# A change to a kernel

A Trainium2 kernel in raw Bass. Each change is traced through the code before it is run; then its result is given, and at the end why.

## The inputs

From the reference program:

~~~python
D_MODEL = 1024
BATCH = 1
SEQ = 128
DEPTH = 2
DEC_BATCH = 1
DEC_SEQ = 256
PAST_LEN = 128
GRID_W = 64
A_HEADS = 4
A_DH = 64
A_DV = 128
B_HEADS = 8
B_DH = 64
NA_ROWS = 8
NA_COLS = 16
C_HEADS = 4
C_DK = 64
C_DV = 128
RET_CHUNK = 128
N_BRANCH = 3
N_EXPERTS = 16
EXPERT_FF = 1024
EC_FACTOR = 2
ROPE_BASE = 10000.0
EPS = 1e-6
Q_BLOCK = 128
NEG_INF = -1e30
A_QK = A_HEADS * 2 * A_DH
A_V = A_HEADS * A_DV
B_W = B_HEADS * B_DH
C_QK = C_HEADS * C_DK
C_V = C_HEADS * C_DV
D_IN = 2 * A_QK + A_V + 3 * B_W + 2 * C_QK + 2 * C_V + N_BRANCH * D_MODEL
kernel_name = 'hybrid_diffusion_trunk_step'
~~~

The reference program's inputs, by name, type and shape:

~~~text
x_prompt: float32 [1, 128, 1024]
x_sample: float32 [1, 256, 1024]
cache_a_k: float32 [1, 2, 128, 4, 2, 64]
cache_a_v: float32 [1, 2, 128, 4, 128]
cache_b_k: float32 [1, 2, 128, 8, 64]
cache_b_v: float32 [1, 2, 128, 8, 64]
state_c_fwd: float32 [1, 2, 4, 64, 128]
state_c_bwd: float32 [1, 2, 4, 64, 128]
c: float32 [1, 1024]
c_ctx: float32 [1024]
w_mod: float32 [2, 1024, 6144]
b_mod: float32 [2, 6144]
norm_mix: float32 [2, 1024]
norm_ffn: float32 [2, 1024]
w_in: float32 [2, 1024, 7680]
diff_lambda: float32 [2, 4, 64]
diff_norm: float32 [2, 512]
na_rpb: float32 [2, 8, 15, 31]
ret_decay: float32 [2, 2, 4]
ret_norm: float32 [2, 512]
w_proj_a: float32 [2, 512, 1024]
w_proj_b: float32 [2, 512, 1024]
w_proj_c: float32 [2, 512, 1024]
w_out: float32 [2, 1024, 1024]
w_router: float32 [2, 1024, 16]
w_exp_gate: float32 [2, 16, 1024, 1024]
w_exp_up: float32 [2, 16, 1024, 1024]
w_exp_down: float32 [2, 16, 1024, 1024]
norm_final: float32 [1024]
~~~

## The kernel

This version passes the check below. Parts that the changes do not touch are left out, as marked.

~~~python
import math
from contextlib import ExitStack
import numpy as np
import concourse.bass as bass
from concourse import mybir
F32 = mybir.dt.float32
ALU = mybir.AluOpType
ACT = mybir.ActivationFunctionType
AX_X = mybir.AxisListType.X
P = 128
D = 1024
KD = D // P
NBLK = 3
T = NBLK * P
CTX = slice(0, P)
LAT = slice(P, T)
DEPTH = 2
GRID_W = 64
HEADS_A = 4
HEADS_B = 8
HEADS_C = 4
RPB_ROWS, RPB_COLS = 15, 31
NE = 16
CAP_CTX = 2 * P // NE
CAP_LAT = 2 * (T - P) // NE
HALF = P // 2
QUAD = 4
QUADS = NE // QUAD
SLOTS = 32
ROWS = CAP_LAT + CAP_CTX
EPS = 1e-6
SCALE = 64 ** -0.5
NEG = -1e30
SLAB = 512
# ... lines 35 to 42 stand in the diff
for _name, _width in (("ident", P), ("ones", P), ("eps", 1), ("one", 1), ("rot", P), ("cos", 2 * P), ("sin", 2 * P),
                      ("below", P), ("above", P), ("is_below", P), ("is_above", P),
                      ("since", P), ("until", P), ("k_until", 1), ("k_since", 1),
                      ("slot", SLOTS), ("window", GRID_W), ("gather_experts", NE)):
# ... lines 47 to 91 left out
    layer = np.zeros((DEPTH, 2), np.float32)
    for l in range(DEPTH):
        lam_init = 0.8 - 0.6 * math.exp(-0.3 * l)
        layer[l] = lam_init, 1.0 - lam_init
    return t, layer
def build(nc, x_in, cvec, cache_kT, cache_v, state_in_dram, w_mod, layer_vectors, layer_scalars,
# ... lines 98 to 102 left out
    with ctx:
# ... lines 104 to 109 left out
        modT_all = sb("modT", [P, DEPTH, 48, 2])
        mod_columns = sb("mod_columns", [P, 12 * 32])
        scale_mix_all = sb("scale_mix", [P, DEPTH, KD, 2])
# ... lines 113 to 115 left out
        square_mem = sb("square", [P, T + SLAB])
        square = square_mem[:, 0:2 * T].rearrange("p (u t) -> p u t", u=2)
        rs = sb("rs", [P, T])
        tmp = sb("tmp", [P, 2, T])
# ... lines 120 to 124 left out
        probsT = wide_cols[:, KD * T + 2048 + 4 * T:KD * T + 2048 + 8 * T].rearrange("p (a b t) -> p a b t", a=2, b=2)
# ... lines 126 to 147 left out
        def c_(name):
            a, b = CONST_AT[name]
            return const[:, a:b]
        ident = c_("ident")
        ones = c_("ones")
# ... lines 153 to 155 left out
        v_rows = dense[:, 24 * T:24 * T + 9 * SLAB].rearrange("p (m b e) -> p m b e", m=3, b=NBLK)
# ... lines 157 to 161 left out
        bias = [bias0, bias1]
# ... lines 163 to 166 left out
        kc_cols = kcT[:].rearrange("p c t -> p (c t)")
# ... lines 168 to 172 left out
        sum_sq = tmp[:, 0, :]
        h_rows = hT[:].rearrange("p k t -> p (k t)").rearrange("p (b d) -> p b d", b=NBLK)
# ... lines 175 to 187 left out
        xgT_by_slot = xgT[:, 0:KD * QUAD * ROWS].rearrange("p (k s) -> p k s", s=ROWS)
        assert 4096 + KD * QUAD * ROWS + 16 == DENSE - 8192
        pick = tmp[:, 0, :].rearrange("p (b e s) -> p b e s", b=NBLK, e=QUAD)
# ... lines 191 to 200 left out
        left = square[:, 0, :]
        chosen = square[:, 1, :]
        place = tmp[:, 0, :]
        psum = ctx.enter_context(nc.psum_tensor("psum", [P, 8, SLAB], F32))
        Z = [0, 1]
        S = [2, 3]
# ... lines 207 to 213 stand in the diff
            counts.append((s, per_layer))
            return s
        counts = []
        def from_layer(layer):
            def at(s, n):
                return layer * [k for other, k in counts if other is s][0] + n
            return at
        slab_in = [sem(f"slab_in{i}") for i in range(RING)]
        slab_rest = [sem(f"slab_rest{i}") for i in range(RING)]
        expert_in = [sem(f"expert_in{i}") for i in range(EXPERT_BUFFERS)]
        chain_in = [sem(f"chain_in{i}") for i in range(CHAIN_MODS)]
# ... lines 225 to 227 left out
        const_in_sb = sem("const_in_sb")
# ... lines 229 to 235 left out
        z_read = sem("z_read")
# ... lines 237 to 255 left out
        nsum = sem("nsum", 2)
        rs_ready = sem("rs_ready", 2)
        mod1_ready = sem("mod1_ready", 1)
# ... lines 259 to 266 stand in the diff
        v_stored = sem("v_stored", 32)
        bias_ready = sem("bias_ready", 2)
        s_full = sem("s_full", 24)
# ... lines 270 to 313 left out
        hr_tr = sem("hr_tr", 2 * NBLK)
        hr_ev = sem("hr_ev", 2 * NBLK)
        rows_zero = sem("rows_zero", 3)
# ... lines 317 to 325 stand in the diff
        pgT_read = sem("pgT_read", QUADS)
        gate_h = sem("gate_h", 2 * NE)
        up_h = sem("up_h", 2 * NE)
        silu_ready = sem("silu_ready", NE)
        hid_ready = sem("hid_ready", NE)
        down_full = sem("down_full", 2 * NE)
        down_act = sem("down_act", NE)
        down_dve = sem("down_dve", NE)
        sc_full = sem("sc_full", KD * QUADS)
        sc_read = sem("sc_read", KD * QUADS)
        V, A_, G, M = nc.vector, nc.scalar, nc.gpsimd, nc.tensor
        def chain(eng, s):
# ... lines 338 to 344 left out
        def transpose(out, in_):
            n = in_.shape[0]
            return M.matmul(out, in_, ident[0:n, 0:n], start=True, stop=True, is_transpose=True)
        UNITS = 12
        A_STEPS = UNITS + 2
        Z_FIRST = 11
# ... lines 351 to 353 left out
                    + [(5, j, "rows") for j in range(NBLK)]
                    + [(6, j, "T") for j in range(4)] + [(7, j, "rows") for j in range(NBLK)]
                    + [(8, j, "T") for j in range(4)])
# ... lines 357 to 376 stand in the diff
            for n in range(1, len(m)):
                steps += [("modT",) + m[n - 1], ("mod",) + m[n]]
            return steps + [("modT",) + m[-1]]
        CHAIN_FILL = [chain_fill(l) for l in range(DEPTH)]
        FILL = [x for l in range(DEPTH) for x in START_FILL[l] + [("z", l, g) for g in range(Z_FIRST)]
                + [y for step in A_FILL[l] + B_FILL[l] for y in step] + CHAIN_FILL[l]]
# ... lines 383 to 395 stand in the diff
                 + [x for b in range(3) for x in (("w_in", 9 + 2 * b), ("branch", b), ("w_in", 10 + 2 * b))] + [("w_out", 0), ("w_out", 1)]
                 for l in range(DEPTH)]
        def landed(l, n):
            before = sum(len([m for m in range(len(SLABS[k])) if m % RING == n % RING]) for k in range(l))
            return 16 * (before + n // RING + 1)
# ... lines 401 to 451 left out
        with nc.Block() as block:
            @block.sync
            def _(sp):
                def load_slab(layer, n):
                    to, of = slab_into(layer, n), slab_source(layer, n)
                    half = to.shape[1] // 2
# ... lines 458 to 466 left out
                for layer in range(DEPTH):
# ... lines 468 to 472 left out
                    EARLY = 3
                    def buffer_free(i):
# ... lines 475 to 483 left out
                        else:
                            wait_slab_free(sp, layer, SLABS[layer].index(FREED_LAST[(3, 5, 6, 7).index(i)]))
                    first_w_in = len(START_MODS[layer])
                    early_at = [SLABS[layer].index(x) for x in (("w_in", 13), ("branch", 2), ("w_in", 14))]
                    for n in range(first_w_in if layer == 0 else 0, len(SLABS[layer])):
                        if n == (first_w_in + 1 if layer == 0 else RING):
                            if layer == 0:
                                sp.dma_start(const[:, CONST_HEAD:], const_in[:, CONST_HEAD:]).then_inc(const_in_sb, 16)
                                sp.dma_start(final_gain[:], norm_final).then_inc(const_in_sb, 16)
                            else:
                                sp.wait_ge(chunk_ready, layer)
                                sp.wait_ge(sc_full, layer * KD * QUADS)
                            sp.dma_start(layer_rows[:], bass.AP(layer_scalars.tensor, layer_scalars.offset + layer * 266, [[0, P], [1, 266]])).then_inc(small_in, 16)
                            sp.dma_start(kcT[:], cache_kT[layer]).then_inc(keys_in, 16)
                        if n == first_w_in + 3:
# ... lines 499 to 501 left out
                            for b in range(2):
                                sp.dma_start(bias[b], rpb_bias[layer, b]).then_inc(bias_in, 16)
                        if n in early_at:
                            buffer_free(early_at.index(n))
                            load_expert(early_at.index(n))
                        if n >= RING:
                            wait_slab_free(sp, layer, n - RING)
                        else:
                            signal, count = expert_used(layer - 1, last_in_buffer(ring_position(layer - 1, n % RING)))
                            sp.wait_ge(signal, count)
                        load_slab(layer, n)
# ... lines 513 to 519 stand in the diff
                        elif i < EXPERT_BUFFERS:
                            buffer_free(i)
                        else:
                            signal, count = expert_used(layer, i - EXPERT_BUFFERS)
# ... lines 524 to 532 left out
            def _(pool):
                link = chain(pool, pool_link)
                pool.wait_ge(const_in_sb, 32)
                for layer in range(DEPTH):
# ... lines 537 to 543 left out
                    for b in bias:
                        rows = b.rearrange("p h (r c) -> p (h r) c", c=GRID_W)
                        G.tensor_tensor(rows, rows, c_("window").unsqueeze(1).to_broadcast([P, 32, GRID_W]), ALU.add).then_inc(bias_ready, 1)
# ... lines 547 to 552 left out
                    G.memset(xgT[:, KD * QUAD * ROWS:KD * QUAD * ROWS + 16], 0.0).then_inc(rows_zero, 1)
            @block.tensor
            def _(pe):
                pe.wait_ge(c_ready, 1)
# ... lines 557 to 573 stand in the diff
                    def mod_slab(l, j):
                        f = f_of("mod", l, j)
                        if (l, j) in CHAIN[layer]:
                            c = CHAIN[layer].index((l, j))
                            pe.wait_ge(chain_in[c], 16 * (layer + 1))
# ... lines 579 to 585 stand in the diff
                            for q in range(4):
                                k = 4 * half + q
                                last = M.matmul(psum[32 * q:32 * q + 32, bank, :], silu_c[:, k, :], w[:, k, :],
                                                start=half == 0, stop=half == 1)
                        last.then_inc(z_full, 1)
                    def mod_transposed(l, j):
# ... lines 592 to 598 stand in the diff
                        n = SLABS[l].index(("w_in", slab))
                        f = f_of("z", l, g)
                        if j == 0:
                            first_half_here(n)
                        bank = bank_free(f)
                        cols = slice(j * P, (j + 1) * P)
                        for k in range(KD):
# ... lines 606 to 611 left out
                            else:
                                last = M.matmul(psum[:, bank, :], hT[:, k, cols], ring[:, n % RING, k, :], start=k == 0, stop=k == KD - 1)
                        last.then_inc(z_full, 1)
                    def a_norm(l, t):
                        f = f_of("norm", l, t)
                        pe.wait_ge(a_sq, at(a_sq, t + 1))
                        M.matmul(psum[:, bank_free(f), 0:T], ones, square[:, t % 2, :], start=True, stop=True).then_inc(z_full, 1)
# ... lines 619 to 624 stand in the diff
                        M.matmul(psum[:, S[c % 2], 0:2 * P], c_("rot"), zT[:, ROTATED[c], LAT], start=True, stop=True).then_inc(rot_full, 1)
                    def fill(step):
                        for kind, l, i in step:
# ... lines 628 to 640 stand in the diff
                            rotated(g - 2)
                    pe.wait_ge(keys_in, at(keys_in, 16))
                    pe.wait_ge(rope_done, at(rope_done, 8))
                    pe.wait_ge(values_in, at(values_in, 16))
                    def scores(n):
                        mixer, u = divmod(n, UNITS)
# ... lines 647 to 659 left out
                    def probs_transposed(n):
                        mixer, u = divmod(n, UNITS)
# ... lines 662 to 671 left out
                    def values(n):
                        mixer, u = divmod(n, UNITS)
# ... lines 674 to 738 left out
                    def c_att(h):
                        c, i = divmod(h, 2)
                        part = slice(64 * i, 64 * i + 64)
# ... lines 742 to 747 left out
                    def c_out(h):
                        c, i = divmod(h, 2)
                        part = slice(64 * i, 64 * i + 64)
# ... lines 751 to 829 left out
                    pe.wait_ge(z_read, f_of(*CHAIN_FILL[layer][2]) + 1)
# ... lines 831 to 841 left out
                    for b in range(NBLK):
                        last = transpose(psum[:, TR[0], b * NE:(b + 1) * NE], place[0:NE, b * P:(b + 1) * P])
                    last.then_inc(slots_tr, 1)
                    pe.wait_ge(hr_ev, at(hr_ev, 2 * NBLK))
                    def gather(quad):
# ... lines 847 to 869 stand in the diff
                                    last = M.matmul(psum[HALF * half:HALF * (half + 1), bank, :], lhsT(k),
                                                    w[:, kk, half * SLAB:(half + 1) * SLAB], start=k == 0, stop=k == KD - 1)
                            last.then_inc(signal, 1)
                    def gathered_chunk(expert):
                        def chunk(k):
                            at = (k * QUAD + expert % QUAD) * ROWS
# ... lines 876 to 884 stand in the diff
                    def up_product(expert):
                        if expert >= 1:
                            pe.wait_ge(hid_ready, at(hid_ready, expert))
                        product(expert, 2, S[1], up_h, gathered_chunk(expert))
                    def hidden_transposed(expert):
                        pe.wait_ge(hid_ready, at(hid_ready, expert + 1))
                        if expert >= 1:
                            pe.wait_ge(ht_read, at(ht_read, expert))
# ... lines 893 to 895 left out
                    def down_product(expert):
                        pe.wait_ge(ht_read, at(ht_read, expert + 1))
                        if expert >= 1:
                            pe.wait_ge(down_act, at(down_act, expert))
                            pe.wait_ge(down_dve, at(down_dve, expert))
                        product(expert, 4, TR[1], down_full, lambda k: hidT[:, k % 4, k // 4, :])
                    def picks_transposed(quad):
                        pe.wait_ge(pick_g_ready, at(pick_g_ready, quad + 1))
                        if quad >= 1:
                            pe.wait_ge(sc_read, at(sc_read, KD * quad))
# ... lines 906 to 908 left out
                    def scatter(quad):
                        pe.wait_ge(down_act, at(down_act, QUAD * (quad + 1)))
                        pe.wait_ge(down_dve, at(down_dve, QUAD * (quad + 1)))
# ... lines 912 to 918 stand in the diff
                            if n >= 4:
                                pe.wait_ge(sc_read, at(sc_read, KD * quad + n - 3))
                            cols = slice((n % 4) * P, (n % 4 + 1) * P)
                            M.matmul(psum[:, SC[n % 4], CTX], out_ctx[n // 4][:, cols], pick_gT[:, CTX], start=True, stop=True)
                            M.matmul(psum[:, SC[n % 4], LAT], out_lat[n // 4][:, cols], pick_gT[:, LAT], start=True, stop=True).then_inc(sc_full, 1)
# ... lines 924 to 929 left out
                    for e in range(NE):
# ... lines 931 to 942 left out
                        if e + 1 < NE:
                            up_product(e + 1)
# ... lines 945 to 953 stand in the diff
                def squares(layer, mixer):
                    at = from_layer(layer)
                    first = mixer * KD
                    for k in range(KD):
                        if mixer:
                            sc.wait_ge(w_read, at(w_read, k + 1))
                        elif layer:
                            sc.wait_ge(sc_read, at(sc_read, 0) - KD + k + 1)
                        if first + k >= 2:
                            sc.wait_ge(sq_used, at(sq_used, first + k - 1))
                        A_.activation(square[:, k % 2, :], xT[:, k, :], ACT.Square).then_inc(sq_ready, 1)
# ... lines 965 to 970 left out
                for layer in range(DEPTH):
                    at = from_layer(layer)
                    modT, scale_mix, scale_ffn = modT_all[:, layer], scale_mix_all[:, layer], scale_ffn_all[:, layer]
                    def inverse_rms(bank, n):
                        sc.wait_ge(nsum, at(nsum, n))
                        link(A_.activation(rs[:], psum[:, bank, 0:T], ACT.Ln, scale=1.0 / D, bias=c_("eps")))
                        A_.activation(rs[:], rs[:], ACT.Exp, scale=-0.5).then_inc(rs_ready, 1)
                    def modulate(mixer, scale, shift):
                        for k in range(KD):
                            if k not in DVE_MODULATES[mixer]:
                                sc.wait_ge(norm_mul, at(norm_mul, mixer * KD + k + 1))
                                for g, cols in enumerate((CTX, LAT)):
                                    last = A_.activation(hT[:, k, cols], hT[:, k, cols], ACT.Identity,
                                                         bias=modT[:, shift + k, g:g + 1], scale=scale[:, k, g:g + 1])
                                last.then_inc(h_act, 1)
                    def read_mod(l, j):
                        f = f_of("mod", l, j)
# ... lines 988 to 999 stand in the diff
                        f = f_of("z", l, g)
# ... lines 1001 to 1007 stand in the diff
                            A_.activation(zT[:, chunk, :], psum[:, Z[f % 2], 0:T], ACT.Copy, scale=s).then_inc(z_read, 1)
                    def read_norm(l, t):
                        f = f_of("norm", l, t)
# ... lines 1011 to 1013 left out
                        A_.activation(tmp[:, t % 2, :], psum[:, Z[f % 2], 0:T], ACT.Ln, scale=1.0 / P, bias=c_("eps")).then_inc(z_read, 1)
                        sc.wait_ge(z_read, f + 1)
                        A_.activation(tmp[:, t % 2, :], tmp[:, t % 2, :], ACT.Exp, scale=-0.5).then_inc(nrs, 1)
                    def read(step):
                        for kind, l, i in step:
# ... lines 1019 to 1029 stand in the diff
                    A_.activation(lamb[:, 2:4], lamb[:, 0:2], ACT.Exp).then_inc(lam_exp, 1)
                    sc.wait_ge(abs_ready, at(abs_ready, 1))
                    link(A_.activation(decay_t[:, 1], decay_t[:, 0], ACT.Exp, scale=-1.0))
                    A_.activation(decay_t[:, 2], decay_t[:, 1], ACT.Ln, bias=c_("one")).then_inc(ln_ready, 1)
# ... lines 1034 to 1038 left out
                    for d, (row, col) in enumerate((("since", "k_until"), ("until", "k_since"))):
                        for c in range(2):
                            for i in range(2):
                                part = slice(64 * i, 64 * i + 64)
# ... lines 1043 to 1045 left out
                    for i in range(2):
                        part = slice(64 * i, 64 * i + 64)
# ... lines 1048 to 1052 left out
                    sc.wait_ge(z_read, f_of("z", layer, 10) + 1)
                    sc.dma_start(new_av[layer], v_rows[:, 0, 0, :]).then_inc(v_stored, 16)
                    sc.dma_start(new_ak[layer], zT[:, AK:AK + 4, CTX]).then_inc(ko_st, 16)
                    def exps(n):
                        mixer, u = divmod(n, UNITS)
# ... lines 1058 to 1063 left out
                        for i in range(2):
                            dst = probs[:, n % 2, i, 0:keys]
                            last = A_.activation(dst, psum[:, S[i], 0:keys] if own else dst, ACT.Exp,
                                                 bias=small[:, n % 2, i:i + 1], scale=SCALE if own else 1.0,
# ... lines 1068 to 1075 left out
                    def read_o(n):
                        mixer, u = divmod(n, UNITS)
# ... lines 1078 to 1114 left out
                    for m in range(3 * KD):
                        if 2 <= m <= HEADS_C + 1:
                            h = m - 2
                            sc.wait_ge(ccen, at(ccen, h + 1))
                            A_.activation(square[:, h % 2, :], c_raw[:, h % 2, :], ACT.Square).then_inc(csq, 1)
                        if 3 <= m <= HEADS_C + 2:
# ... lines 1121 to 1124 left out
                            A_.activation(c_rs[:, h % 2, :], psum[:, TR[1], 0:T], ACT.Ln, scale=1.0 / P, bias=c_("eps")).then_inc(crs, 1)
                            sc.wait_ge(crs, at(crs, h + 1))
                            A_.activation(c_rs[:, h % 2, :], c_rs[:, h % 2, :], ACT.Exp, scale=-0.5).then_inc(crs_read, 1)
                        if 1 <= m <= HEADS_C:
# ... lines 1129 to 1132 left out
                            A_.activation(c_raw[:, h % 2, :], psum[:, O[h % 2], 0:T], ACT.Copy).then_inc(co_read, 1)
# ... lines 1134 to 1136 left out
                        A_.activation(gate_e[m % 2], psum[:, Z[1], 0:T], ACT.Exp, scale=-1.0).then_inc(gate_exp, 1)
# ... lines 1138 to 1145 left out
                    for n in range(2 * NBLK):
                        A_.activation(h_rows[:, n // 2, (n % 2) * 512:(n % 2 + 1) * 512], psum[:, H_BANKS[n], :], ACT.Copy).then_inc(hr_ev, 1)
                    read(CHAIN_FILL[layer][3:6])
                    sc.wait_ge(stored, at(stored, 32))
# ... lines 1150 to 1156 stand in the diff
                        sc.wait_ge(gate_h, at(gate_h, 2 * expert + 2))
                        if expert >= 1:
                            sc.wait_ge(hid_ready, at(hid_ready, expert))
                        A_.activation(act, psum[:, S[0], :], ACT.Silu).then_inc(silu_ready, 1)
                    late = CHAIN_FILL[layer][6:]
                    read_gathered(0)
                    silu(0)
                    read(late[0:3])
                    for e in range(NE):
# ... lines 1166 to 1173 stand in the diff
                        A_.activation(hidT.rearrange("p q h s -> p (q h s)"), psum[:, TR[0], :], ACT.Copy).then_inc(ht_read, 1)
                        if e == 0:
                            read(late[5:])
                        if nth == 2 and quad + 1 < QUADS:
                            read_gathered(quad + 1)
                        sc.wait_ge(down_full, at(down_full, 2 * e + 2))
# ... lines 1180 to 1188 stand in the diff
                then = chain(dve, dve_link)
                steps = [0, 0]
                def add_square(layer, mixer, k):
                    at = from_layer(layer)
                    first = mixer * KD
                    dve.wait_ge(sq_ready, at(sq_ready, first + k + 1))
                    if k:
                        dve.wait_ge(sq_used, at(sq_used, first + k))
                        V.tensor_tensor(sum_sq, sum_sq, square[:, k % 2, :], ALU.add).then_inc(sq_used, 1)
                    else:
                        V.tensor_copy(sum_sq, square[:, 0, :]).then_inc(sq_used, 1)
                def finish_mods(l, first, last):
                    dve.wait_ge(vec_in, 16)
                    dve.wait_ge(z_read, f_of("modT", l, last) + 1)
                    cols = slice(4 * first, 4 * (last + 1))
                    n = 4 * (last + 1 - first)
                    of = mod_columns[:, 32 * first:32 * (last + 1)].rearrange("p (c q g) -> p c g q", q=4, g=2)
                    then(V.reduce_sum(modT_all[:, l, cols, :], of, axis=AX_X))
                    then(V.tensor_tensor(modT_all[:, l, cols, :], modT_all[:, l, cols, :],
                                         vecT_all[:, l, cols].unsqueeze(2).to_broadcast([P, n, 2]), ALU.add))
                def finish_scale(l, out, rows, gain):
                    return V.scalar_tensor_tensor(out=out[:, l], in0=modT_all[:, l, rows, :], scalar=1.0,
                                                  in1=vecT_all[:, l, gain].unsqueeze(2).to_broadcast([P, KD, 2]), op0=ALU.add, op1=ALU.mult)
# ... lines 1212 to 1215 left out
                for layer in range(DEPTH):
                    at = from_layer(layer)
                    modT, scale_mix, scale_ffn, vecT = modT_all[:, layer], scale_mix_all[:, layer], scale_ffn_all[:, layer], vecT_all[:, layer]
                    def normed(mixer, is_modulated, scale, shift):
                        dve.wait_ge(rs_ready, at(rs_ready, 1 + mixer))
                        for k in range(KD):
                            V.tensor_tensor(hT[:, k, :], xT[:, k, :], rs[:], ALU.mult).then_inc(norm_mul, 1)
                        is_modulated()
                        for k in DVE_MODULATES[mixer]:
                            dve.wait_ge(norm_mul, at(norm_mul, mixer * KD + k + 1))
                            for g, cols in enumerate((CTX, LAT)):
                                last = V.tensor_scalar(hT[:, k, cols], hT[:, k, cols], scale[:, k, g:g + 1], modT[:, shift + k, g:g + 1],
# ... lines 1228 to 1236 stand in the diff
                        dve.wait_ge(const_in_sb, 32)
                    dve.wait_ge(small_in, at(small_in, 16))
                    dve.wait_ge(norm_mul, at(norm_mul, KD))
                    pairs = lam_rows.rearrange("p (a i) d -> p a i d", i=2)
                    prod = rs[:, 0:P].rearrange("p (a d) -> p a d", a=2)
# ... lines 1242 to 1253 left out
                    for c in range(8):
# ... lines 1255 to 1259 left out
                        V.tensor_tensor(zT[:, ROTATED[c], LAT], zT[:, ROTATED[c], LAT], tmp[:, c % 2, 0:2 * P], ALU.add).then_inc(rope_done, 1)
                    def row_max(n):
                        mixer, u = divmod(n, UNITS)
# ... lines 1263 to 1280 left out
                    def normalise(n):
                        mixer, u = divmod(n, UNITS)
# ... lines 1283 to 1398 left out
                    def then_of(part, ins):
                        steps[part] += 1
                        ins.then_inc(top_link[part], 1)
                    def wait_for(part):
                        if steps[part]:
                            dve.wait_ge(top_link[part], steps[part])
                    for r in range(CAP_LAT // 8):
                        for part, (cols, cap) in enumerate(parts):
                            if r < cap // 8:
                                wait_for(part)
                                then_of(part, V.max(best[rows, 8 * part:8 * part + 8], left[rows, cols]))
                        for part, (cols, cap) in enumerate(parts):
                            if r < cap // 8:
                                wait_for(part)
                                then_of(part, V.match_replace(left[rows, cols], best[rows, 8 * part:8 * part + 8], left[rows, cols], -1.0))
                    for part, (cols, cap) in enumerate(parts):
                        wait_for(part)
                        then_of(part, V.tensor_scalar(chosen[rows, cols], left[rows, cols], 0.0, None, ALU.is_lt))
                    for part, (cols, cap) in enumerate(parts):
                        wait_for(part)
                        then_of(part, V.tensor_tensor_scan(place[rows, cols], chosen[rows, cols], chosen[rows, cols], 0.0, ALU.add, ALU.max))
                    for part, (cols, cap) in enumerate(parts):
                        wait_for(part)
                        V.tensor_tensor(place[rows, cols], place[rows, cols], chosen[rows, cols], ALU.mult).then_inc(slots_ready, 1)
                    dve.wait_ge(slots_tr, at(slots_tr, 1))
                    V.tensor_copy(slot_of, psum[:, TR[0], 0:NBLK * NE].rearrange("p (b e) -> p b e", b=NBLK)).then_inc(slots_ev, 1)
                    dve.wait_ge(slots_ev, at(slots_ev, 1))
                    dve.wait_ge(rows_zero, at(rows_zero, 3))
                    def choose(quad):
# ... lines 1428 to 1442 stand in the diff
                        if expert >= 1:
                            dve.wait_ge(ht_full, at(ht_full, expert))
                        V.tensor_tensor(hid, act, psum[:, S[1], :], ALU.mult).then_inc(hid_ready, 1)
                    def residual(quad):
                        for n in range(KD):
# ... lines 1448 to 1451 left out
                            last.then_inc(sc_read, 1)
# ... lines 1453 to 1457 left out
                    for e in range(NE):
                        quad, nth = divmod(e, QUAD)
# ... lines 1460 to 1469 stand in the diff
                            if quad + 1 < QUADS:
                                choose(quad + 1)
                        if e + 1 < NE:
                            gated(e + 1)
                        if nth == 2 and quad + 1 < QUADS:
# ... lines 1475 to 1490 left out
def kernel(**inputs):
# ... lines 1492 to 1507 left out
    bias = _np.zeros((DEPTH, 2, P, HEADS_B, 4, GRID_W), _np.float32)
# ... lines 1509 to 1553 left out
~~~

## The check

Each version is built for the chip and then run in the instruction-level simulator with its race detector on. The run must end, and the outputs must be finite and agree with the reference within bounds. A version can fail by a data race, a semaphore race, a deadlock, NaN or inf, wrong values, a read of memory that it has not written, or a refusal by the build. The simulator fills memory that was never written with NaN and refuses most reads of bytes that still belong to an earlier tile.

## Change 1, to the kernel above

~~~diff
--- before.py
+++ after.py
@@ -35,8 +35,8 @@
 RING = 4
 EXPERT_SLABS = 6
 EXPERT_BUFFERS = 9
-CHAIN_MODS = 6
-DVE_MODULATES = ((0, 2, 3, 5, 6), (2, 4, 7))
+CHAIN_MODS = 3
+DVE_MODULATES = ((6, 7), (6, 7))
 DENSE = 3 * KD * SLAB + 1552
 CONST_AT = {}
 _at = 0
@@ -207,7 +207,7 @@
         TR = [4, 7]
         O = [5, 6]
         H_BANKS = Z + S + O
-        XG = [Z[0], Z[1], O[0]]
+        XG = [Z[0], Z[1], O[0], O[1]]
         SC = [Z[0], Z[1], O[0], O[1]]
         def sem(name, per_layer=0):
             s = ctx.enter_context(nc.semaphore(name))
@@ -259,8 +259,8 @@
         mod2_ready = sem("mod2_ready", 1)
         mod3_ready = sem("mod3_ready", 1)
         norm_mul = sem("norm_mul", 2 * KD)
-        h_act = sem("h_act", KD)
-        h_dve = sem("h_dve", KD)
+        h_act = sem("h_act", 2 * KD - len(DVE_MODULATES[0]) - len(DVE_MODULATES[1]))
+        h_dve = sem("h_dve", len(DVE_MODULATES[0]) + len(DVE_MODULATES[1]))
         rot_full = sem("rot_full", 8)
         rope_done = sem("rope_done", 8)
         ko_st = sem("ko_st", 32)
@@ -317,9 +317,9 @@
         cg_exp = sem("cg_exp", 1)
         pick_ready = sem("pick_ready", QUADS)
         pick_g_ready = sem("pick_g_ready", QUADS)
-        xg_full = sem("xg_full", 3 * QUADS)
+        xg_full = sem("xg_full", 4 * QUADS)
         xg_act = sem("xg_act", 2 * QUADS)
-        xg_dve = sem("xg_dve", QUADS)
+        xg_dve = sem("xg_dve", 2 * QUADS)
         ht_full = sem("ht_full", NE)
         ht_read = sem("ht_read", NE)
         pgT_full = sem("pgT_full", QUADS)
@@ -357,20 +357,22 @@
         EXPERT_ORDER = ([(0, s) for s in range(4)]
                         + [x for e in range(NE) for x in [(e + 1, s) for s in range(4) if e + 1 < NE] + [(e, 4), (e, 5)]])
         assert len(EXPERT_ORDER) == NE * EXPERT_SLABS
-        START_MODS = [[0, 1, 2, 3], [4, 5]]
-        DENSE_MODS = [[4, 5, 6, 7, 8, 9], [6, 7, 8, 9]]
-        CHAIN = [[(0, 10), (0, 11), (1, 0), (1, 1), (1, 2), (1, 3)], [(1, 10), (1, 11)]]
+        START_MODS = [[0, 1, 2, 3], [2, 3]]
+        DENSE_MODS = [[4, 5, 6, 7, 8, 9, 11], [4, 5, 6, 7, 8, 9]]
+        CHAIN = [[(0, 10), (1, 0), (1, 1)], [(1, 10), (1, 11)]]
         START_FILL = [[("mod", 0, 0), ("mod", 0, 1), ("modT", 0, 0), ("mod", 0, 2), ("modT", 0, 1), ("mod", 0, 3), ("modT", 0, 2), ("modT", 0, 3)],
-                      [("mod", 1, 4), ("mod", 1, 5), ("modT", 1, 4), ("modT", 1, 5)]]
+                      [("mod", 1, 2), ("modT", 1, 2), ("mod", 1, 3), ("modT", 1, 3)]]
         A_FILL = [[[("z", l, Z_FIRST + t)] for t in range(14)] for l in range(DEPTH)]
         def dense_mods(l):
             m = DENSE_MODS[l]
             steps = [[("mod", l, m[0]), ("mod", l, m[1])]]
             for n in range(1, len(m)):
                 steps.append([("modT", l, m[n - 1])] + ([("mod", l, m[n + 1])] if n + 1 < len(m) else [("modT", l, m[n])]))
-            return steps + [[]] * (6 - len(steps))
-        B_FILL = [[[("norm", l, t), ("z", l, 25 + t)] for t in range(4)] + [[("z", l, 25 + t)] for t in range(4, 8)] + dense_mods(l)
+            return [[]] * (A_STEPS - 7 - len(steps)) + steps
+        B_FILL = [[[("norm", l, t), ("z", l, 25 + t)] for t in range(4)] + [[("z", l, 25 + t)] for t in range(4, 7)]
+                  + [([("z", l, 32)] if t == 0 else []) + step for t, step in enumerate(dense_mods(l))]
                   for l in range(DEPTH)]
+        assert all(len(steps) == A_STEPS for steps in B_FILL)
         def chain_fill(l):
             m = CHAIN[l]
             steps = [("mod",) + m[0]]
@@ -383,13 +385,18 @@
         def f_of(kind, l, i):
             return FILL.index((kind, l, i))
         DENSE_FILLERS = [f_of("mod", l, 10) for l in range(DEPTH)]
+        def filler_bank(f):
+            return (S if FILL[f] in START_FILL[1] else Z)[f % 2]
         ALL_FILLERS = [f_of(*CHAIN_FILL[l][-1]) + 1 for l in range(DEPTH)]
         def mod_rows(l, j):
-            if (l, j) in CHAIN[0] + CHAIN[1]:
-                return kc_cols[:, (j % 2) * SLAB:(j % 2 + 1) * SLAB]
+            chain = CHAIN[0] + CHAIN[1]
+            if (l, j) in chain:
+                u = chain.index((l, j)) % 2
+                return kc_cols[:, u * SLAB:(u + 1) * SLAB]
             if j in START_MODS[l]:
-                return probsT.rearrange("p a b t -> p (a b t)")[:, (j % 2) * SLAB:(j % 2 + 1) * SLAB]
-            return (square, tmp)[j % 2].rearrange("p u t -> p (u t)")[:, 0:SLAB]
+                u = START_MODS[l].index(j) % 2
+                return probsT.rearrange("p a b t -> p (a b t)")[:, u * SLAB:(u + 1) * SLAB]
+            return (square, tmp)[DENSE_MODS[l].index(j) % 2].rearrange("p u t -> p (u t)")[:, 0:SLAB]
         def mod_parts(j):
             return mod_columns[:, 32 * j:32 * j + 32]
         SLABS = [[("mod", j) for j in START_MODS[l]] + [("w_in", j) for j in range(9)] + [("mod", j) for j in DENSE_MODS[l]]
@@ -513,7 +520,7 @@
                     for c, (l, j) in enumerate(CHAIN[layer]):
                         buffer_free(CHAIN_AT[c])
                         sp.dma_start(whole_slab(BUFFERS[layer][CHAIN_AT[c]]), w_mod[l, j]).then_inc(chain_in[c], 16)
-                    for i in range(EARLY, NE * EXPERT_SLABS):
+                    for i in [6, 3, 7, 8, 4, 5] + list(range(EXPERT_BUFFERS, NE * EXPERT_SLABS)):
                         if i in CHAIN_AT[0:len(CHAIN[layer])]:
                             l, j = CHAIN[layer][CHAIN_AT.index(i)]
                             sp.wait_ge(z_full, f_of("mod", l, j) + 1)
@@ -557,17 +564,17 @@
                 pe.wait_ge(head_in, 16)
                 for layer in range(DEPTH):
                     at = from_layer(layer)
-                    def first_half_here(n):
-                        pe.wait_ge(slab_in[n % RING], landed(layer, n))
-                    def second_half_here(n):
-                        pe.wait_ge(slab_rest[n % RING], landed(layer, n))
-                    def slab_here(n):
-                        first_half_here(n)
-                        second_half_here(n)
+                    def first_half_here(n, l=layer):
+                        pe.wait_ge(slab_in[n % RING], landed(l, n))
+                    def second_half_here(n, l=layer):
+                        pe.wait_ge(slab_rest[n % RING], landed(l, n))
+                    def slab_here(n, l=layer):
+                        first_half_here(n, l)
+                        second_half_here(n, l)
                     def bank_free(f):
                         if f >= 2:
                             pe.wait_ge(z_read, f - 1)
-                        return Z[f % 2]
+                        return filler_bank(f)
                     def norm_sum(bank, n):
                         pe.wait_ge(sq_used, at(sq_used, n))
                         M.matmul(psum[:, bank, 0:T], ones, sum_sq, start=True, stop=True).then_inc(nsum, 1)
@@ -579,7 +586,7 @@
                             w = whole_slab(BUFFERS[layer][CHAIN_AT[c]])
                         else:
                             n = SLABS[l].index(("mod", j))
-                            slab_here(n)
+                            slab_here(n, l)
                             w = ring[:, n % RING]
                         bank = bank_free(f)
                         for half in range(2):
@@ -592,7 +599,7 @@
                         f = f_of("modT", l, j)
                         pe.wait_ge(z_read, max(f_of("mod", l, j) + 1, f - 1))
                         for c in range(4):
-                            last = transpose(psum[:, Z[f % 2], c * P:(c + 1) * P], mod_rows(l, j)[:, c * P:(c + 1) * P])
+                            last = transpose(psum[:, filler_bank(f), c * P:(c + 1) * P], mod_rows(l, j)[:, c * P:(c + 1) * P])
                         last.then_inc(z_full, 1)
                     def z_group(l, g):
                         slab, j, kind = Z_GROUPS[g]
@@ -619,6 +626,7 @@
                     def rotated(c):
                         pe.wait_ge(z_read, f_of("z", layer, c) + 1)
                         if c == 0:
+                            pe.wait_ge(const_in_sb, 32)
                             pe.wait_ge(rs_ready, at(rs_ready, 1))
                         if c >= 2:
                             pe.wait_ge(rope_done, at(rope_done, c - 1))
@@ -628,13 +636,12 @@
                             {"mod": mod_slab, "modT": mod_transposed, "z": z_group, "norm": a_norm}[kind](l, i)
                     if layer == 0:
                         fill(START_FILL[0][:3])
-                        norm_sum(S[0], KD)
+                        norm_sum(TR[0], KD)
                         fill(START_FILL[0][3:])
-                        pe.wait_ge(const_in_sb, 32)
                     else:
-                        pe.wait_ge(sc_read, at(sc_read, 0) - 2)
-                        fill(START_FILL[layer])
-                        norm_sum(S[0], KD)
+                        fill(START_FILL[layer][1:3])
+                        norm_sum(TR[0], KD)
+                        fill(START_FILL[layer][3:])
                     for g in range(Z_FIRST):
                         z_group(layer, g)
                         if g >= 2 and g - 2 < 8:
@@ -847,23 +854,29 @@
                         pe.wait_ge(pick_ready, at(pick_ready, quad + 1))
                         if quad == 0:
                             pe.wait_ge(z_read, f_of(*CHAIN_FILL[layer][0:6][-1]) + 1)
+                        else:
+                            pe.wait_ge(pgT_read, at(pgT_read, quad))
                         if quad >= 2:
                             pe.wait_ge(sc_read, at(sc_read, KD * (quad - 1)))
-                        for k in range(KD):
-                            for b in (1, 2):
-                                last = M.matmul(psum[:, XG[k // 4], (k % 4) * P:(k % 4 + 1) * P], h_rows[:, b, k * P:(k + 1) * P],
-                                                pick[:, b].rearrange("p e s -> p (e s)"), start=b == 1, stop=b == 2)
-                            if k % 4 == 3:
-                                last.then_inc(xg_full, 1)
-                        for k in range(KD):
-                            last = M.matmul(psum[:, XG[2], k * HALF:(k + 1) * HALF], h_rows[:, 0, k * P:(k + 1) * P],
-                                            pick[:, 0, :, 0:CAP_CTX], start=True, stop=True)
-                        last.then_inc(xg_full, 1)
+                        for half in range(2):
+                            chunks = range(4 * half, 4 * half + 4)
+                            for k in chunks:
+                                for b in (1, 2):
+                                    last = M.matmul(psum[:, XG[half], (k % 4) * P:(k % 4 + 1) * P], h_rows[:, b, k * P:(k + 1) * P],
+                                                    pick[:, b].rearrange("p e s -> p (e s)"), start=b == 1, stop=b == 2)
+                            last.then_inc(xg_full, 1)
+                            for k in chunks:
+                                last = M.matmul(psum[:, XG[2 + half], (k % 4) * HALF:(k % 4 + 1) * HALF], h_rows[:, 0, k * P:(k + 1) * P],
+                                                pick[:, 0, :, 0:CAP_CTX], start=True, stop=True)
+                            last.then_inc(xg_full, 1)
                     def product(expert, s0, bank, signal, lhsT):
                         for s in (s0, s0 + 1):
                             i = EXPERT_ORDER.index((expert, s))
                             w = BUFFERS[layer][i % EXPERT_BUFFERS]
                             pe.wait_ge(expert_in[i % EXPERT_BUFFERS], expert_landed(layer, i))
+                            if expert % QUAD == 0 and s < 2:
+                                pe.wait_ge(xg_act, at(xg_act, 2 * (expert // QUAD) + s + 1))
+                                pe.wait_ge(xg_dve, at(xg_dve, 2 * (expert // QUAD) + s + 1))
                             for kk in range(KD // 2):
                                 k = (s % 2) * (KD // 2) + kk
                                 for half in range(2):
@@ -876,9 +889,6 @@
                             return xgT[:, at:at + HALF]
                         return chunk
                     def gate_product(expert):
-                        if expert % QUAD == 0:
-                            pe.wait_ge(xg_act, at(xg_act, 2 * (expert // QUAD + 1)))
-                            pe.wait_ge(xg_dve, at(xg_dve, expert // QUAD + 1))
                         if expert >= 1:
                             pe.wait_ge(silu_ready, at(silu_ready, expert))
                         product(expert, 0, S[0], gate_h, gathered_chunk(expert))
@@ -912,7 +922,7 @@
                         pe.wait_ge(pgT_read, at(pgT_read, quad + 1))
                         if quad + 1 < QUADS:
                             pe.wait_ge(xg_act, at(xg_act, 2 * (quad + 2)))
-                            pe.wait_ge(xg_dve, at(xg_dve, quad + 2))
+                            pe.wait_ge(xg_dve, at(xg_dve, 2 * (quad + 2)))
                         if quad == 0:
                             pe.wait_ge(z_read, ALL_FILLERS[layer])
                         for n in range(KD):
@@ -945,9 +955,13 @@
                         if nth == 2 and quad + 1 < QUADS:
                             gather(quad + 1)
                         down_product(e)
+                    if layer + 1 < DEPTH:
+                        pe.wait_ge(silu_ready, at(silu_ready, NE))
+                        pe.wait_ge(hid_ready, at(hid_ready, NE))
+                        fill(START_FILL[layer + 1][0:1])
                     scatter(QUADS - 1)
                 pe.wait_ge(sq_used, 2 * KD * DEPTH + KD)
-                M.matmul(psum[:, S[0], 0:T], ones, sum_sq, start=True, stop=True).then_inc(nsum, 1)
+                M.matmul(psum[:, TR[0], 0:T], ones, sum_sq, start=True, stop=True).then_inc(nsum, 1)
             @block.scalar
             def _(sc):
                 link = chain(sc, act_link)
@@ -988,12 +1002,12 @@
                         sc.wait_ge(z_full, f + 1)
                         if j == DENSE_MODS[l][0] and (l, j) not in CHAIN[layer]:
                             sc.wait_ge(a_done, at(a_done, 4))
-                        A_.activation(mod_rows(l, j), psum[:, Z[f % 2], :], ACT.Copy).then_inc(z_read, 1)
+                        A_.activation(mod_rows(l, j), psum[:, filler_bank(f), :], ACT.Copy).then_inc(z_read, 1)
                     def read_modT(l, j):
                         f = f_of("modT", l, j)
                         sc.wait_ge(z_full, f + 1)
                         A_.activation(mod_parts(j).rearrange("p (c q g) -> p c q g", c=4, q=4),
-                                      psum[:, Z[f % 2], :].rearrange("p (c q w) -> p c q w", c=4, q=4)[:, :, :, 0:2],
+                                      psum[:, filler_bank(f), :].rearrange("p (c q w) -> p c q w", c=4, q=4)[:, :, :, 0:2],
                                       ACT.Copy).then_inc(z_read, 1)
                     def read_z(l, g):
                         slab, j, kind = Z_GROUPS[g]
@@ -1001,7 +1015,7 @@
                         sc.wait_ge(z_full, f + 1)
                         if kind == "rows":
                             mixer = {2: 0, 5: 1, 7: 2}[slab]
-                            A_.activation(v_rows[:, mixer, j, :], psum[:, Z[f % 2], :], ACT.Copy).then_inc(z_read, 1)
+                            A_.activation(v_rows[:, mixer, j, :], psum[:, filler_bank(f), :], ACT.Copy).then_inc(z_read, 1)
                         else:
                             chunk = {0: AQ, 1: AK, 3: BQ, 4: BK, 6: CQ, 8: CG}[slab] + j
                             s = SCALE if chunk in (CK, CK + 1) else 1.0
@@ -1019,11 +1033,12 @@
                             {"mod": read_mod, "modT": read_modT, "z": read_z, "norm": read_norm}[kind](l, i)
                     if layer == 0:
                         read(START_FILL[0][:3])
-                        inverse_rms(S[0], 1)
+                        inverse_rms(TR[0], 1)
                         read(START_FILL[0][3:])
                     else:
-                        read(START_FILL[layer])
-                        inverse_rms(S[0], 1)
+                        read(START_FILL[layer][1:3])
+                        inverse_rms(TR[0], 1)
+                        read(START_FILL[layer][3:])
                     sc.wait_ge(mod1_ready, at(mod1_ready, 1))
                     modulate(0, scale_mix, 0)
                     sc.wait_ge(lam_sum, at(lam_sum, 1))
@@ -1150,7 +1165,7 @@
                     A_.preload_act_table(ACT.Silu)
                     def read_gathered(quad):
                         for part in range(2):
-                            sc.wait_ge(xg_full, at(xg_full, 3 * quad + part + 1))
+                            sc.wait_ge(xg_full, at(xg_full, 4 * quad + 2 * part + 1))
                             A_.activation(xgT_by_slot[:, 16 * part:16 * (part + 1), 0:CAP_LAT],
                                           psum[:, XG[part], :].rearrange("p (k s) -> p k s", s=CAP_LAT), ACT.Copy).then_inc(xg_act, 1)
                     def silu(expert):
@@ -1166,8 +1181,6 @@
                         quad, nth = divmod(e, QUAD)
                         if e + 1 < NE:
                             silu(e + 1)
-                        else:
-                            A_.preload_act_table_set("natural_log_exp_and_others")
                         if e == 0:
                             read(late[3:5])
                         sc.wait_ge(ht_full, at(ht_full, e + 1))
@@ -1180,9 +1193,13 @@
                         for half in range(2):
                             last = A_.activation(out_lat[half][SLOTS * nth:SLOTS * (nth + 1)], psum[HALF * half:HALF * half + CAP_LAT, TR[1], :], ACT.Copy)
                         last.then_inc(down_act, 1)
+                        if e == NE - 1:
+                            A_.preload_act_table_set("natural_log_exp_and_others")
+                    if layer + 1 < DEPTH:
+                        read(START_FILL[layer + 1][0:1])
                     squares(layer + 1, 0)
                 sc.wait_ge(nsum, 2 * DEPTH + 1)
-                link(A_.activation(rs[:], psum[:, S[0], 0:T], ACT.Ln, scale=1.0 / D, bias=c_("eps")))
+                link(A_.activation(rs[:], psum[:, TR[0], 0:T], ACT.Ln, scale=1.0 / D, bias=c_("eps")))
                 A_.activation(rs[:], rs[:], ACT.Exp, scale=-0.5).then_inc(rs_ready, 1)
             @block.vector
             def _(dve):
@@ -1228,9 +1245,8 @@
                                                        ALU.mult, ALU.add)
                             last.then_inc(h_dve, 1)
                     def first_modulation():
-                        if layer == 0:
-                            finish_mods(0, 0, 3)
-                            finish_scale(0, scale_mix_all, slice(8, 16), slice(48, 56)).then_inc(mod1_ready, 1)
+                        finish_mods(layer, 0, 3)
+                        finish_scale(layer, scale_mix_all, slice(8, 16), slice(48, 56)).then_inc(mod1_ready, 1)
                         dve.wait_ge(mod1_ready, at(mod1_ready, 1))
                     normed(0, first_modulation, scale_mix, 0)
                     if layer == 0:
@@ -1428,15 +1444,17 @@
                         experts = slice(QUAD * quad, QUAD * (quad + 1))
                         shape = [P, NBLK, QUAD, SLOTS]
                         if quad:
-                            dve.wait_ge(xg_full, at(xg_full, 3 * quad))
+                            dve.wait_ge(xg_full, at(xg_full, 4 * quad))
                             dve.wait_ge(pgT_full, at(pgT_full, quad))
                         V.tensor_tensor(pick, c_("slot").unsqueeze(1).unsqueeze(1).to_broadcast(shape),
                                         slot_of[:, :, experts].unsqueeze(3).to_broadcast(shape), ALU.is_equal).then_inc(pick_ready, 1)
                         dve.wait_ge(pick_ready, at(pick_ready, quad + 1))
                         V.tensor_tensor(pick_g, pick, aff[:, :, experts].unsqueeze(3).to_broadcast(shape), ALU.mult).then_inc(pick_g_ready, 1)
                     def read_gathered(quad):
-                        dve.wait_ge(xg_full, at(xg_full, 3 * quad + 3))
-                        V.tensor_copy(xgT_by_slot[:, :, CAP_LAT:ROWS], psum[:, XG[2], :].rearrange("p (k s) -> p k s", s=CAP_CTX)).then_inc(xg_dve, 1)
+                        for part in range(2):
+                            dve.wait_ge(xg_full, at(xg_full, 4 * quad + 2 * part + 2))
+                            V.tensor_copy(xgT_by_slot[:, 16 * part:16 * (part + 1), CAP_LAT:ROWS],
+                                          psum[:, XG[2 + part], 0:4 * HALF].rearrange("p (k s) -> p k s", s=CAP_CTX)).then_inc(xg_dve, 1)
                     def gated(expert):
                         dve.wait_ge(silu_ready, at(silu_ready, expert + 1))
                         dve.wait_ge(up_h, at(up_h, 2 * expert + 2))
@@ -1460,10 +1478,8 @@
                         if nth == 0 and quad:
                             residual(quad - 1)
                         if e == 1:
+                            dve.wait_ge(z_read, ALL_FILLERS[layer])
                             finish_mods(layer, 10, 11)
-                            if layer + 1 < DEPTH:
-                                finish_mods(layer + 1, 0, 3)
-                                finish_scale(layer + 1, scale_mix_all, slice(8, 16), slice(48, 56)).then_inc(mod1_ready, 1)
                         if nth == 1:
                             dve.wait_ge(pgT_full, at(pgT_full, quad + 1))
                             V.tensor_copy(pick_gT, psum[:, SC[3], 0:T]).then_inc(pgT_read, 1)
~~~

### Trace

1. Inventory.
- Constants: `CHAIN_MODS` 3, so `chain_in` has 3 semaphores; `DVE_MODULATES` now (6,7) twice; `XG` gains bank O[1]=6.
- Semaphores per layer: `h_act` 12, `h_dve` 4, `xg_full` 16, `xg_dve` 8.
- Lists: `START_MODS`, `DENSE_MODS`, `CHAIN`, their fills, and `B_FILL` padding.
- `filler_bank` sends START_FILL[1] to S. `mod_rows` picks parity by list index.
- SP: expert loads 3 to 8 reordered.
- PE: helpers take `l`; `const_in_sb` wait moves to `rotated(0)`; norm sum moves to TR[0]; gather in halves; xg waits move into `product`; next layer's first mod is issued before the last scatter.
- ACT: same moves, table preload later. DVE: `finish_mods(layer, 0, 3)` each layer, two-part `read_gathered`, wait on `ALL_FILLERS`.

2. Is each mod computed once? Layer 0: start 0-3, dense 4-9 and 11, chain 10. Layer 1: chain of layer 0 gives 0,1; start 2,3; dense 4-9; chain 10,11. All twelve appear twice overall, once per layer.

3. Do the B steps add up? Layer 0 has 7 dense mods, so `dense_mods` makes 1+6=7 steps and 14-7-7=0 pads. Layer 1 has 6, so one pad. 4+3+7=14, and z 32 joins the first of the seven. The new assertion holds, and z 32 (slab 8) still precedes the dense mods, as in `SLABS`.

4. Filler numbers. Layer 0: 8 start, 33 z, 4 norm, 14 dense = 59; chain is 59-64. START_FILL[1] is 65-68, z begins at 69. Layer 1's chain begins at 65+4+33+4+12=118. The old numbers were 57 and 118, so bank parities are unchanged.

5. Row buffers. Dense alternates square/tmp by index: mod m2 rewrites square only after its z_full, which follows modT m0 on PE; matmuls complete in program order. Chain order (0,10),(1,0),(1,1),(1,10),(1,11) gives u=0,1,0,1,0. `mod (1,1)` follows `modT (0,10)`. No overlap in flight.

6. `CHAIN_FILL[0]` has 6 entries, so `[0:6][-1]` is modT (1,1), `[3:6]` is full, and `late` is empty. Layer 1 has 4 entries, as in the passing code, whose `late` was empty too; the slices printed accept that.

7. `mod_columns` is shared by layers. Layer 0's chain overwrites parts 0,1 for layer 1; `finish_mods(0, 0, 3)` came before `mod1_ready` in layer 0. Is (0,10) ready at e=1? `finish_mods(layer, 10, 11)` waits modT 11, which is now dense and earlier than modT 10. The added `dve.wait_ge(z_read, ALL_FILLERS[layer])` covers it: value 65 in layer 0. In layer 1, `finish_mods(1, 0, 3)` waits modT (1,3), filler 68, z_read 69; parts 0,1,2 are all earlier. `mod1_ready` rises once per layer, matching 2 in layer 1.

8. Early START mod (filler 65, bank S[1]=3). PE waits `silu_ready` and `hid_ready` at NE, so S[0] and S[1] have been read. `slab_here(0, 1)` waits `landed(1, 0)`. SP loads it after `expert_used(0, last_in_buffer(...))`; the last expert slabs belong to down product 15, already issued by PE. SP's `sc_full` wait stands at n == RING, after that load, so no cycle appears in printed lines.

9. ACT now copies that mod into `probsT` beside the last scatter. Could scatter sources lie there? `probsT` ends at 3072+2048+3072=8192 floats of `wide_cols`, two 4096-float slabs. Four ring slabs, three in dense (12288, then xgT's 1552 making 13840) and two in wide would make nine expert buffers. That fits the count, so the area would hold expert weights, all consumed before z_full 66. The placements of `out_lat` and `pick_gT` are left out.

10. Start of layer 1. PE: fillers 66, 67, norm sum, 68. ACT: read 65, squares, read 66, 67, inverse_rms, read 68. Filler 66 waits z_read 66, which ACT gives before squares. No circle. Z banks were last used by scatter: z 69 follows `norm_sum`, whose `sq_used` needs all squares, and square k=7 needs `sc_read` full. Closed. S for `rotated(0)`: it waits z_read of z 0, past 69.

11. TR[0]=4: last hidden transpose was read under `ht_read` before down_product(15). The Ln read is covered by `rs_ready` in `rotated(0)` before later use. The final sum and final Ln both use TR[0].

12. `const_in_sb`: identity and ones are used under `head_in`; `rot` is first used in `rotated(0)`, where the wait now stands.

13. Gather. Increments: half 0 gives 4q+1 (Z0), 4q+2 (O0); half 1 gives 4q+3 (Z1), 4q+4 (O1). ACT waits 4q+1, 4q+3; DVE waits 4q+2, 4q+4. Each reader's bank has finished. Bank O[1] was last used by `hr_ev` reads for quad 0, and by `pick_gT` later: `pgT_read` at quad closes it. Scatter of quad-2 is closed by `sc_read`; scatter(quad-1) waits both xg counters, 2(quad+1) in its own terms.

14. Does `picks_transposed` into SC[3]=O[1] respect DVE's new read? The gate product of expert 4q waits xg_dve 2q+2. Its call site is left out; DVE consumes it at nth 1, consistent with a call after that gate product, but the printed lines do not settle it.

15. The split waits: chunk k reads 64 columns from slot 4k+e of 48. For e%4=0, k=3: columns 576 to 640, slots 12 and 13, inside part 0 (slots 0-15). Expert e%4=3 would cross into slot 16, but it runs after s=1 of expert 4q waited for part 1. Overwriting by quad+1 waits xg_full, behind up_product(4q+3) on PE.

16. `choose` waits xg_full 4*quad before rewriting `pick`. Shapes: 4*64=256 columns as 16 slots of 16 into `16*part` onward. The DVE reads PSUM and writes SBUF, which is legal.

17. SP order [6,3,7,8,4,5] covers 3 to 8 once. Chain weights are loaded before; each chain slot waits for its mod's z_full, and all three chain mods precede experts. `CHAIN_AT` and `buffer_free` bodies are left out.

18. `h_act` 12 and `h_dve` 4 match the printed increments: (8-2)*2 and 2*2. The consumers are left out; a literal KD there would hang, and 5+3 happened to equal KD before. That cannot be decided here.

19. Weighing. No printed line fails. The riskiest new access is ACT's early write to `probsT` and bank S beside the last scatter, closed for the banks by the silu/hid waits at NE. Remaining risk is in unseen waits on `h_dve` and in the pick transpose site. The forecast is a pass.

Verdict before the run: it passes the check (chance of passing: 75 in 100).

### Result

The version passed the check. It also gave the right result on a Trainium2 chip.

## Why change 1 passed

A near version failed with a data race:

~~~text
PsumBankConflict: PSUM bank conflict (core 0): DVE READ(psum) and the earlier PE WRITE(psum) both use PSUM bank 5, partitions 0-31, and nothing orders them: the earlier instruction is PE instruction #1179 and engine DVE is only synchronized with PE instructions through #1169.
Prior Instruction I-2285 :  PE Matmult out=[dt.float32@psum_set+2880:[[4096, 128], [1, 64]]] in=[dt.float32@tmp_set:[[768, 128], [32, 4], [1, 16]], dt.float32@hT_set+640:[[3072, 128], [1, 128]]] start_tensor_calc=True stop_tensor_calc=True tile_size=(128, 128) tile_position=(0, 0) 
[cut]
~~~

From that version to this one:

~~~diff
--- before.py
+++ after.py
@@ -208,5 +208,5 @@
         O = [5, 6]
         H_BANKS = Z + S + O
-        XG = [Z[0], Z[1], O[0]]
+        XG = [Z[0], Z[1], O[0], O[1]]
         SC = [Z[0], Z[1], O[0], O[1]]
         def sem(name, per_layer=0):
@@ -260,6 +260,6 @@
         mod3_ready = sem("mod3_ready", 1)
         norm_mul = sem("norm_mul", 2 * KD)
-        h_act = sem("h_act", KD)
-        h_dve = sem("h_dve", KD)
+        h_act = sem("h_act", 2 * KD - len(DVE_MODULATES[0]) - len(DVE_MODULATES[1]))
+        h_dve = sem("h_dve", len(DVE_MODULATES[0]) + len(DVE_MODULATES[1]))
         rot_full = sem("rot_full", 8)
         rope_done = sem("rope_done", 8)
@@ -855,4 +855,6 @@
                         if quad == 0:
                             pe.wait_ge(z_read, f_of(*CHAIN_FILL[layer][0:6][-1]) + 1)
+                        else:
+                            pe.wait_ge(pgT_read, at(pgT_read, quad))
                         if quad >= 2:
                             pe.wait_ge(sc_read, at(sc_read, KD * (quad - 1)))
@@ -865,5 +867,5 @@
                             last.then_inc(xg_full, 1)
                             for k in chunks:
-                                last = M.matmul(psum[:, XG[2], k * HALF:(k + 1) * HALF], h_rows[:, 0, k * P:(k + 1) * P],
+                                last = M.matmul(psum[:, XG[2 + half], (k % 4) * HALF:(k % 4 + 1) * HALF], h_rows[:, 0, k * P:(k + 1) * P],
                                                 pick[:, 0, :, 0:CAP_CTX], start=True, stop=True)
                             last.then_inc(xg_full, 1)
@@ -1453,5 +1455,5 @@
                             dve.wait_ge(xg_full, at(xg_full, 4 * quad + 2 * part + 2))
                             V.tensor_copy(xgT_by_slot[:, 16 * part:16 * (part + 1), CAP_LAT:ROWS],
-                                          psum[:, XG[2], 256 * part:256 * (part + 1)].rearrange("p (k s) -> p k s", s=CAP_CTX)).then_inc(xg_dve, 1)
+                                          psum[:, XG[2 + part], 0:4 * HALF].rearrange("p (k s) -> p k s", s=CAP_CTX)).then_inc(xg_dve, 1)
                     def gated(expert):
                         dve.wait_ge(silu_ready, at(silu_ready, expert + 1))
~~~

The near version broke in the context half of `gather`, now delivered in two parts. DVE is released at `4 * quad + 2 * part + 2`, so it copies part 0 while PE is still multiplying half 1.

In the near version both halves wrote `XG[2]`, bank 5. Its message shows this. The write is at `psum_set+2880`; 2880 - 2560 = 320 = 5 × 64, and `hT_set+640` is 5 × 128, so k = 5 of half 1. DVE was synchronized through #1169. Eight latent matmuls and k = 4 follow, which makes k = 5 #1179. The DVE read is likely part 0, columns 0 to 255. The bytes are disjoint but the bank is the same. The message and the Trainium skill's PSUM page agree on the deciding rule: engines are ordered by bank and 32-partition quadrant, not by address.

Here `XG[2 + half]` on PE and `XG[2 + part]` on DVE use bank 5, then bank 6, and each count follows the last matmul into its bank. Bank 6 is also `SC[3]`, which DVE reads into `pick_gT`. The added `pe.wait_ge(pgT_read, at(pgT_read, quad))` keeps the next gather behind that read. This version without that wait is not run. The repair also corrects the per-layer totals of `h_act` and `h_dve`, which the message does not concern. The simulator and the chip both accepted this version.

The trace in hindsight. One remark in step 18 is too broad: a literal KD would hang a wait on `h_dve`, which gets 4 increments per layer, but a wait on `h_act`, which gets 12, would pass early instead. Step 13 decided it: it put the four counts on Z0, O0, Z1 and O1, said "Each reader's bank has finished", and closed bank 6 with `pgT_read`. Step 19 ranked the early `probsT` write as riskier than this split, though the near version failed on the split. Steps 9, 14, 17 and 18 rested partly on left-out lines, and step 9's buffer placement was a guess. The pass shows no fault from the early write to `probsT`, from where `picks_transposed` is called, from the reordered loads, or from waits on `h_act` and `h_dve` against the new totals of 12 and 4. It does not show which unseen line orders each.

To carry over. When one PSUM result is split so that a reader starts on the first part while TensorE writes the second, check that the parts lie in different banks or different 32-partition quadrants, not just different columns, and that the added bank's other users are waited for.
